# A change to a kernel

A Trainium2 kernel in Tile for eight cores. Each change is traced through the code before it is run; then its result is given, and at the end why.

## The reference

~~~python
import jax, jax.numpy as jnp
from jax import lax
import numpy as np
D_MODEL = 1024
BATCH = 1
SEQ = 2048
DEPTH = 1
CHUNK = 64
MEM_LEN = 256
D_CONV = 3 * D_MODEL // 8
CONV_K = 31
D_POOL = 3 * D_MODEL // 8
POOL_WINDOWS = (2, 4, 8, 16)
N_POOL_GROUPS = len(POOL_WINDOWS)
POOL_GROUP = D_POOL // N_POOL_GROUPS
D_MEM = D_MODEL - D_CONV - D_POOL
N_MEM_HEADS = 4
MEM_HEAD_DIM = D_MEM // N_MEM_HEADS
D_MIX = D_CONV + D_POOL + D_MEM
D_IN = 2 * D_CONV + D_POOL + D_MEM
D_FF = 11 * D_MODEL // 4
FFN_K = 3
LN_EPS = 1e-5
DEEPNORM_ALPHA = (2.0 * DEPTH) ** 0.25
DEEPNORM_BETA = (8.0 * DEPTH) ** -0.25
kernel_name = "hybrid_conv_pool_memxattn_deepnorm_encoder"
def layer_norm(x, g, b):
    xf = x.astype(jnp.float32)
    mu = jnp.mean(xf, axis=-1, keepdims=True)
    var = jnp.mean(jnp.square(xf - mu), axis=-1, keepdims=True)
    return ((xf - mu) * lax.rsqrt(var + LN_EPS) * g.astype(jnp.float32) + b.astype(jnp.float32)).astype(x.dtype)
def causal_depthwise_conv(u, w, b):
    k, c = w.shape
    y = lax.conv_general_dilated(
        u, w[:, None, :].astype(u.dtype), window_strides=(1,), padding=[(k - 1, 0)],
        dimension_numbers=("NWC", "WIO", "NWC"), feature_group_count=c)
    return y + b.astype(u.dtype)
def pool_mixer(u, w_pool, scale):
    s = u.shape[1]
    uf = u.astype(jnp.float32)
    c = jnp.cumsum(uf, axis=1)
    maxw = max(POOL_WINDOWS)
    cp = jnp.pad(c, ((0, 0), (maxw, 0), (0, 0)))
    t1 = jnp.arange(1, s + 1, dtype=jnp.float32)[:, None]
    outs = []
    for g, w in enumerate(POOL_WINDOWS):
        lo, hi = g * POOL_GROUP, (g + 1) * POOL_GROUP
        win_sum = c[:, :, lo:hi] - cp[:, maxw - w:maxw - w + s, lo:hi]
        outs.append(win_sum / jnp.minimum(t1, float(w)) - uf[:, :, lo:hi])
    d = jnp.stack(outs, axis=2).astype(u.dtype)
    y = jnp.einsum("bsgc,gcd->bsgd", d, w_pool).reshape(u.shape)
    return y * scale
def memory_cross_attention(q, mem, w_mk, w_mv):
    b, s, _ = q.shape
    m = mem.shape[1]
    qh = q.reshape(b, s, N_MEM_HEADS, MEM_HEAD_DIM)
    kh = (mem @ w_mk).reshape(b, m, N_MEM_HEADS, MEM_HEAD_DIM)
    vh = (mem @ w_mv).reshape(b, m, N_MEM_HEADS, MEM_HEAD_DIM)
    scores = jnp.einsum("bshd,bmhd->bhsm", qh, kh).astype(jnp.float32) * (MEM_HEAD_DIM ** -0.5)
    probs = jax.nn.softmax(scores, axis=-1).astype(vh.dtype)
    o = jnp.einsum("bhsm,bmhd->bshd", probs, vh)
    return o.reshape(b, s, D_MEM)
def mixer(x, mem, w_in, conv_w, conv_b, conv_ln_g, conv_ln_b, pool_w, pool_scale, w_mk, w_mv, w_out):
    h = x @ w_in
    a_val = h[..., :D_CONV]
    a_gate = h[..., D_CONV:2 * D_CONV]
    p_in = h[..., 2 * D_CONV:2 * D_CONV + D_POOL]
    q = h[..., 2 * D_CONV + D_POOL:]
    a = a_val * jax.nn.sigmoid(a_gate)
    a = causal_depthwise_conv(a, conv_w, conv_b)
    a = jax.nn.silu(layer_norm(a, conv_ln_g, conv_ln_b))
    p = pool_mixer(p_in, pool_w, pool_scale)
    mo = memory_cross_attention(q, mem, w_mk, w_mv)
    return jnp.concatenate([a, p, mo], axis=-1) @ w_out
def conv_ffn(x, w_up, ffn_conv_w, ffn_conv_b, w_down):
    u = causal_depthwise_conv(x @ w_up, ffn_conv_w, ffn_conv_b)
    g = u[..., :D_FF]
    v = u[..., D_FF:]
    return (jax.nn.silu(g) * v) @ w_down
def setup_float32(seed: int = 0) -> dict:
    key = jax.random.key(0)
    ks = jax.random.split(key, 24)
    f32 = jnp.float32
    nrm = lambda k, shape, s: jax.random.normal(k, shape, f32) * s
    L = DEPTH
    return {
        "x": nrm(ks[0], (BATCH, SEQ, D_MODEL), 1.0),
        "mem": nrm(ks[1], (BATCH, MEM_LEN, D_MODEL), 1.0),
        "ln0_g": 1.0 + nrm(ks[2], (D_MODEL,), 0.02),
        "ln0_b": nrm(ks[3], (D_MODEL,), 0.02),
        "w_in": nrm(ks[4], (L, D_MODEL, D_IN), D_MODEL ** -0.5),
        "conv_w": nrm(ks[5], (L, CONV_K, D_CONV), CONV_K ** -0.5),
        "conv_b": nrm(ks[6], (L, D_CONV), 0.02),
        "conv_ln_g": 1.0 + nrm(ks[7], (L, D_CONV), 0.02),
        "conv_ln_b": nrm(ks[8], (L, D_CONV), 0.02),
        "pool_w": nrm(ks[9], (L, N_POOL_GROUPS, POOL_GROUP, POOL_GROUP), POOL_GROUP ** -0.5),
        "pool_scale": 1.0 + nrm(ks[10], (L, D_POOL), 0.1),
        "w_mk": nrm(ks[11], (L, D_MODEL, D_MEM), D_MODEL ** -0.5),
        "w_mv": nrm(ks[12], (L, D_MODEL, D_MEM), D_MODEL ** -0.5 * DEEPNORM_BETA),
        "w_out": nrm(ks[13], (L, D_MIX, D_MODEL), D_MIX ** -0.5 * DEEPNORM_BETA),
        "ln1_g": 1.0 + nrm(ks[14], (L, D_MODEL), 0.02),
        "ln1_b": nrm(ks[15], (L, D_MODEL), 0.02),
        "w_up": nrm(ks[16], (L, D_MODEL, 2 * D_FF), D_MODEL ** -0.5),
        "ffn_conv_w": nrm(ks[17], (L, FFN_K, 2 * D_FF), FFN_K ** -0.5),
        "ffn_conv_b": nrm(ks[18], (L, 2 * D_FF), 0.02),
        "w_down": nrm(ks[19], (L, D_FF, D_MODEL), D_FF ** -0.5 * DEEPNORM_BETA),
        "ln2_g": 1.0 + nrm(ks[20], (L, D_MODEL), 0.02),
        "ln2_b": nrm(ks[21], (L, D_MODEL), 0.02),
    }
def reference_float32(x, mem, ln0_g, ln0_b, w_in, conv_w, conv_b, conv_ln_g, conv_ln_b, pool_w, pool_scale,
              w_mk, w_mv, w_out, ln1_g, ln1_b, w_up, ffn_conv_w, ffn_conv_b, w_down, ln2_g, ln2_b):
    x = layer_norm(x, ln0_g, ln0_b)
    for l in range(DEPTH):
        y = mixer(x, mem, w_in[l], conv_w[l], conv_b[l], conv_ln_g[l], conv_ln_b[l],
                  pool_w[l], pool_scale[l], w_mk[l], w_mv[l], w_out[l])
        x = layer_norm(DEEPNORM_ALPHA * x + y, ln1_g[l], ln1_b[l])
        y = conv_ffn(x, w_up[l], ffn_conv_w[l], ffn_conv_b[l], w_down[l])
        x = layer_norm(DEEPNORM_ALPHA * x + y, ln2_g[l], ln2_b[l])
    return x
_drawn_inputs = setup_float32
def setup_float32(seed=0):
    import zlib
    import numpy as np
    out = dict(_drawn_inputs(seed))
    spreads = {}
    factors = {'mem': 3.846,
     'ln0_g': 2.669,
     'ln0_b': 2.992,
     'conv_b': 7.414,
     'conv_ln_g': 40.429,
     'conv_ln_b': 44.094,
     'w_mk': 4.455,
     'w_mv': 3.731,
     'ln1_g': 2.757,
     'ln1_b': 2.748,
     'ffn_conv_b': 6.926,
     'ln2_g': 8.744,
     'ln2_b': 8.128}
    for name, (base, spread) in spreads.items():
        noise = np.random.default_rng([zlib.crc32(name.encode()), seed]).standard_normal(out[name].shape)
        drawn = base * np.exp(spread * noise) if base else spread * noise
        out[name] = __import__('jax').numpy.asarray(drawn.astype(out[name].dtype))
    for name, factor in factors.items():
        out[name] = (out[name] * factor).astype(out[name].dtype)
    return out
def setup_inputs():
    return {k: jnp.asarray(v).astype(jnp.bfloat16) for k, v in setup_float32(0).items()}
def reference(**inputs):
    out = reference_float32(**{k: v.astype(jnp.float32) for k, v in inputs.items()})
    return jax.tree.map(lambda v: v.astype(jnp.bfloat16), out)
~~~

## The kernel

This version passes the check below. Parts that the changes do not touch are left out, as marked.

~~~python
from contextlib import ExitStack
import ml_dtypes
import numpy as np
from concourse import bass, mybir
from concourse.libnrt import (
    PhysicalAddress,
    get_dma_mask_from_physical,
    logical_to_physical_core_id,
)
A = mybir.AluOpType
F = mybir.ActivationFunctionType
E = mybir.EngineType
BF = mybir.dt.bfloat16
F32 = mybir.dt.float32
AX = mybir.AxisListType
ALPHA = 2.0 ** 0.25
EPS = 1e-5
WINDOWS = (2, 4, 8, 16)
KC = 31
T = 256
HALO = 32
NW = T + HALO
# ... lines 23 to 25 left out
def _pool_tables():
# ... lines 27 to 29 left out
    for g, w in enumerate(WINDOWS):
# ... lines 31 to 45 left out
def _peer(arm, rank):
    logical = arm.logical - arm.logical % 8 + rank
    return logical_to_physical_core_id(logical, arm.node_id_4, trn_type="TRN2")
def _mask(src, dst):
    return get_dma_mask_from_physical(src, dst)
def _send(tcc, arm, rank, dst, src, sem):
    me, to = int(arm) % 128, _peer(arm, rank)
    pa = PhysicalAddress.from_phys(to)
    tcc.remote_dma(
        dst,
        src,
        remote_sem=sem,
        pid=pa.pnc,
        routing_id=pa.rid,
        dma_engine_mask=_mask(me, to),
    )
def _arrivals(arm, ranks):
    me = int(arm) % 128
    return sum(bin(_mask(_peer(arm, r), me)).count("1") for r in ranks)
def kernel(tc, ins, outs):
# ... lines 66 to 73 left out
    t_i4 = nc.inline_tensor(np.tile(np.eye(32), (4, 1)).astype(bf16), name="t_i4")
    pm = np.concatenate([np.tile(np.eye(128 // g), (g, g)) / g for g in (2, 4)], axis=1)
    t_pm = nc.inline_tensor(pm.astype(np.float32), name="t_pm")
    hm = np.ones((8, 128), np.float32)
    hm[0] = 0
    t_hm = nc.inline_tensor(hm, name="t_hm")
    ctx = ExitStack()
    cp = ctx.enter_context(tc.sbuf_pool(name="const", bufs=1))
    ev = ctx.enter_context(tc.sbuf_pool(name="work", bufs=2))
    ps = ctx.enter_context(tc.psum_pool(name="ps", bufs=8))
    pid = nc.sync.partition_id()
    def ct(shape, dt, name):
        return cp.tile(shape, dt, name=name)
    early = ExitStack()
    ep = early.enter_context(tc.sbuf_pool(name="early", bufs=1))
    def et(shape, dt, name):
        return ep.tile(shape, dt, name=name)
    x = ins["x"][0]
    xt = [et([128, 1024], BF, f"xt{i}") for i in range(2)]
    xh = et([32, 1024], BF, "xh")
    ident = ct([128, 128], BF, "ident")
    mem_t = [et([128, 1024], BF, f"mem{i}") for i in range(2)]
    wk = et([128, 8, 256], BF, "wk")
    wv = et([128, 8, 256], BF, "wv")
# ... lines 98 to 104 stand in the diff
    wo = ins["w_out"][0].rearrange("(k p) n -> k p n", p=128)
    tb0 = et([128, 4, 256], BF, "tb0")
    tb1 = et([128, 4, 128], BF, "tb1")
    tbh = et([128, 4, 256], BF, "tbh")
# ... lines 109 to 165 stand in the diff
    def load_up(b):
        t = ev.tile([128, 8, 2, 256], BF, name="wup", bufs=6)
        for h in range(2):
            nc.sync.dma_start(out=t[:, :, h, :], in_=wup_src[:, :, h, 256 * b : 256 * (b + 1)])
        wup.append(t)
    def load_down(a, b):
        nc.sync.dma_start(out=wd[:, a:b], in_=wd_src[:, a:b])
    def bank(shape=(128, 1024)):
        return ps.tile(list(shape), BF, name="pt", tag="b")
    def mmbank(shape=(128, 512)):
        return ps.tile(list(shape), F32, name="mm", tag="b")
    def finish_stats(mv, n, eps):
        nc.vector.tensor_scalar(out=mv[:n, 2:3], in0=mv[:n, 1:2], scalar1=eps, scalar2=None, op0=A.add)
        nc.gpsimd.tensor_tensor(out=mv[:n, 3:4], in0=mv[:n, 2:3], in1=half[:n], op=A.pow)
    def stats(chunks, n=128, eps=EPS):
        st = ev.tile([128, 2, 6], F32, name="st", bufs=4)
        mv = ev.tile([128, 6], F32, name="mv", bufs=4)
        for i, c in enumerate(chunks):
            nc.vector.bn_stats(out=st[:n, i], in_=c)
        nc.vector.bn_aggr(out=mv[:n, 0:2], in_=st[:n, 0 : len(chunks)])
        finish_stats(mv, n, eps)
        return mv[:n, 0:1], mv[:n, 3:4], mv
    def minus_mu_rs(mv, n=128):
        nc.vector.scalar_tensor_tensor(out=mv[:n, 4:5], in0=mv[:n, 0:1], scalar=-1.0, in1=mv[:n, 3:4], op0=A.mult, op1=A.mult)
        return mv[:n, 4:5]
# ... lines 191 to 223 stand in the diff
        for k in range(8):
            nc.tensor.transpose(p_[:, 128 * k : 128 * k + 128], mem_t[i][:, 128 * k : 128 * k + 128], ident[:])
        nc.scalar.activation(
            out=memT[:, :, 128 * i : 128 * i + 128], in_=p_[:].rearrange("p (k t) -> p k t", k=8), func=F.Copy
        )
    kT = et([128, 2, 256], BF, "kT")
    vv = et([128, 2, 256], BF, "vv")
    p_ = mmbank()
    for c in range(2):
        for k in range(8):
            nc.tensor.matmul(p_[:, 256 * c : 256 * c + 256], wk[:, k, 128 * c : 128 * c + 128], memT[:, k, :],
                             start=(k == 0), stop=(k == 7))
    nc.scalar.activation(out=kT[:].rearrange("p a b -> p (a b)"), in_=p_[:], func=F.Copy)
    for kk in range(0, 8, 2):
        p_ = bank()
        for k in (kk, kk + 1):
            o = 512 * (k - kk)
            for i in range(2):
                nc.tensor.transpose(p_[:, o + 32 + 128 * i : o + 160 + 128 * i],
                                    xn[i][:, 128 * k : 128 * k + 128], ident[:])
            nc.tensor.transpose(p_[:, o : o + 32], xhn[:, 128 * k : 128 * k + 128], ident[0:32, 0:32])
        for k in (kk, kk + 1):
            o = 512 * (k - kk)
            g_, b_ = gb("ln0", k)
            if kk % 4:
# ... lines 249 to 273 stand in the diff
    nc.vector.tensor_scalar(
        out=wT[:], in0=p_[:, 0:96].rearrange("p (q k) -> p q k", k=32)[:, :, 0:KC],
        scalar1=0.5, scalar2=None, op0=A.mult,
    )
    nc.gpsimd.tensor_tensor(
        out=Wd[:],
        in0=i4[:].unsqueeze(1).to_broadcast([128, 3 * KC, 32]),
# ... lines 281 to 301 stand in the diff
        for k in range(8):
# ... lines 303 to 321 stand in the diff
        for c in range(2):
            for hh in range(2):
                nc.tensor.matmul(S[hh][:, 256 * c : 256 * c + 256],
                                 qT[64 * hh : 64 * hh + 64, c, 128 * t : 128 * t + 128],
                                 kT[64 * hh : 64 * hh + 64, c, :], start=True, stop=True)
        sm = ev.tile([128, 4, 4], F32, name="sm")
        for hh in range(2):
            nc.vector.tensor_reduce(out=sm[:, 0, 2 * hh : 2 * hh + 2], in_=S[hh][:].rearrange("p (c m) -> p c m", c=2),
                                    axis=AX.X, op=A.max)
            nc.vector.tensor_scalar(out=sm[:, 1, 2 * hh : 2 * hh + 2], in0=sm[:, 0, 2 * hh : 2 * hh + 2], scalar1=-0.125,
                                    scalar2=None, op0=A.mult)
            for c in range(2):
                j = 2 * hh + c
                nc.scalar.activation(out=P[t][:, j, :], in_=S[hh][:, 256 * c : 256 * c + 256], func=F.Exp,
                                     scale=0.125, bias=sm[:, 1, j : j + 1], accum_out=sm[:, 2, j : j + 1])
        nc.vector.reciprocal(out=sm[:, 3, :], in_=sm[:, 2, :])
        for j in range(4):
            nc.vector.tensor_scalar(out=P[t][:, j, :], in0=P[t][:, j, :], scalar1=sm[:, 3, j : j + 1],
# ... lines 340 to 359 stand in the diff
        for q in range(3):
            nc.tensor.transpose(p_[:, 128 * q : 128 * q + 128], yT[:, q, 128 * t : 128 * t + 128], ident[:])
        mu, rs, _ = stats([p_[:, 0:384]])
# ... lines 363 to 376 stand in the diff
        for j in range(4):
            for m in range(2):
                o = 128 * (2 * j + m)
                nc.tensor.transpose(p_[:, o : o + 128], P[t][:, j, 128 * m : 128 * m + 128], ident[:])
        if t:
# ... lines 382 to 393 stand in the diff
            for hh in range(2):
                j = 2 * hh + c
                nc.tensor.matmul(p_[64 * hh : 64 * hh + 64, 256 * c : 256 * c + 256],
# ... lines 397 to 412 stand in the diff
    nc.vector.tensor_copy(out=fv[:].rearrange("p v c -> p (v c)"), in_=p_[:, 0:176])
    nc.vector.tensor_scalar(out=fv[:, :, 22:44], in0=fv[:, :, 22:44], scalar1=1.0 / ALPHA, scalar2=None, op0=A.mult)
    EPS1 = EPS / ALPHA**2
    x1T = ct([128, 8, 256], BF, "x1T")
    xn1 = [ct([128, 1024], BF, f"xn1{i}") for i in range(2)]
    zb = {}
    def out_mm(t, n, ks, start, stop):
        if start:
            zb[t, n] = mmbank()
        p_ = zb[t, n]
        for j, k in enumerate(ks):
            nc.tensor.matmul(p_[:], mixT[:, k, 128 * t : 128 * t + 128], w_out[:, k, 512 * n : 512 * n + 512],
                             start=(start and j == 0), stop=(stop and k == ks[-1]))
            if start and j == 0:
                for i in range(4):
# ... lines 428 to 441 stand in the diff
                k = 4 * n + i
                nc.tensor.transpose(p_[:, 128 * i : 128 * i + 128], xn1[t][:, 128 * k : 128 * k + 128], ident[:])
            for i in range(4):
                k = 4 * n + i
                g_, b_ = gb("ln1", k)
                dst, src = x1T[:, k, 128 * t : 128 * t + 128], p_[:, 128 * i : 128 * i + 128]
                if n == 0:
# ... lines 449 to 457 stand in the diff
    wd = lp.tile([128, 22, 1024], BF, name="wd")
    load_down(0, 6)
    u01 = ct([128, 2, 22, 2], F32, "u01")
    ulast = ct([128, 88], BF, "ulast")
    uprev = ct([128, 88], BF, "uprev")
    nc.vector.memset(uprev[:], 0.0)
    ul4 = ulast[:].rearrange("p (h i t) -> p h i t", h=2, t=2)
    NP = 6
    banks = {}
    def up_mm(i, lo, hi):
        if i not in banks:
            banks[i] = mmbank()
        w = wup[i // 2]
        for h in range(2):
            for k in (0, 4, 1, 5, 2, 6, 3, 7):
                nc.tensor.matmul(banks[i][:, 256 * h + lo : 256 * h + hi],
                                 w[:, k, h, 128 * (i % 2) : 128 * (i % 2) + 128], x1T[:, k, lo:hi],
                                 start=(k == 0), stop=(k == 7))
    def up_post(i):
        u = banks.pop(i)[:].rearrange("p (h t) -> p h t", h=2)
        nc.vector.tensor_copy(out=u01[:, :, i, :], in_=u[:, :, 0:2])
        nc.vector.tensor_copy(out=ul4[:, :, i, :], in_=u[:, :, 254:256])
        acc = []
        for h in range(2):
            c = 22 * h + i
            a = ev.tile([128, 256], F32, name=f"acc{h}", bufs=2)
            nc.scalar.activation(out=a[:], in_=u[:, h, :], func=F.Identity, scale=fv[:, 2, c : c + 1], bias=fv[:, 3, c : c + 1])
            nc.vector.scalar_tensor_tensor(out=a[:, 1:256], in0=u[:, h, 0:255], scalar=fv[:, 1, c : c + 1],
                                           in1=a[:, 1:256], op0=A.mult, op1=A.add)
            r = ev.tile([128, 256], BF, name=f"accb{h}", bufs=3)
            nc.vector.scalar_tensor_tensor(out=r[:, 2:256], in0=u[:, h, 0:254], scalar=fv[:, 0, c : c + 1],
                                           in1=a[:, 2:256], op0=A.mult, op1=A.add)
            acc.append(r)
        sg = ev.tile([128, 256], BF, name="sg", bufs=3)
# ... lines 492 to 497 stand in the diff
            load_up(6)
            load_up(7)
            load_down(6, 12)
        if i == 6:
            load_up(8)
            load_up(9)
            load_up(10)
            load_down(12, 22)
        if i < NP:
            up_mm(i, 128, 256)
        else:
            up_mm(i, 0, 256)
        up_post(i)
    with tc.collective(replica_groups=GROUPS, shared_outs=[uprev[:]], sems=1) as tcc:
        for arm in tc.SwitchCoreId([E.Pool]):
            r = arm.logical % 8
            if r < 7:
                _send(tcc, arm, r + 1, uprev[:], ulast[:], tcc.sems[0])
            else:
                tcc.wait_entry_barrier(synchronizes=[uprev[:]])
            if r > 0:
                tcc.wait_inc(tcc.sems[0], _arrivals(arm, [r - 1]), acquire=[uprev[:]])
    V = ct([128, 44, 4], F32, "V")
    fix = ct([128, 44, 2], F32, "fix")
    tmp = ct([128, 44, 2], F32, "tmp")
    nc.vector.tensor_copy(out=V[:, :, 2:4], in_=u01[:].rearrange("p h i t -> p (h i) t"))
    nc.vector.tensor_copy(out=V[:, :, 0:2], in_=uprev[:].rearrange("p (c t) -> p c t", t=2))
    def fvb(v):
        return fv[:, v, :].unsqueeze(2).to_broadcast([128, 44, 2])
    nc.vector.tensor_tensor(out=fix[:], in0=V[:, :, 0:2], in1=fvb(0), op=A.mult)
    nc.vector.tensor_tensor(out=tmp[:], in0=V[:, :, 1:3], in1=fvb(1), op=A.mult)
    nc.vector.tensor_tensor(out=fix[:], in0=fix[:], in1=tmp[:], op=A.add)
    nc.vector.tensor_tensor(out=tmp[:], in0=V[:, :, 2:4], in1=fvb(2), op=A.mult)
    nc.vector.tensor_tensor(out=fix[:], in0=fix[:], in1=tmp[:], op=A.add)
    nc.vector.tensor_tensor(out=fix[:], in0=fix[:], in1=fvb(3), op=A.add)
# ... lines 533 to 591 stand in the diff
                    if i == 0:
                        tcc.wait_entry_barrier(synchronizes=[every[i][:]])
# ... lines 594 to 602 stand in the diff
~~~

## The check

Each version is built for the chip and then run in the instruction-level simulator with its race detector on. The run must end, and the outputs must be finite and agree with the reference within bounds. A version can fail by a data race, a semaphore race, a deadlock, NaN or inf, wrong values, a read of memory that it has not written, or a refusal by the build. The simulator fills memory that was never written with NaN and refuses most reads of bytes that still belong to an earlier tile. Tile gives a tile its slot at its first write; tiles of one tag take their slots in the order in which the code first writes them, while other ready work may be reordered; a deadlock over slots is found when the kernel is built.

## Change 1, to the kernel above

~~~diff
--- before.py
+++ after.py
@@ -98,7 +98,8 @@
     w_in = et([128, 8, 1408], BF, "w_in")
     wi = ins["w_in"][0].rearrange("(k p) n -> p k n", p=128)
     hmask = ct([128, 1], F32, "hmask")
-    vec = et([48, 128], BF, "vec")
+    vecA = et([16, 128], BF, "vecA")
+    vecB = et([28, 128], BF, "vecB")
     cw = et([32, 384], BF, "cw")
     i4 = et([128, 32], BF, "i4")
     w_out = et([128, 8, 1024], BF, "w_out")
@@ -109,57 +110,53 @@
     wp = et([96, 6, 128], BF, "wp")
     fvec = et([44, 4, 128], BF, "fvec")
     pmat = ct([128, 256], F32, "pmat")
+    def small(eng, dst, nm):
+        src = ins[nm][:] if nm.startswith("ln0") else ins[nm][0]
+        eng.dma_start(out=dst, in_=src.rearrange("(r f) -> r f", f=128))
+    wiv = lambda a, b, lo, hi: nc.sync.dma_start(out=w_in[:, a:b, lo:hi], in_=wi[:, a:b, lo:hi])
+    vrow = {"ln0_g": 0, "ln0_b": 8, "ln1_g": 0, "ln1_b": 8, "conv_b": 16, "conv_ln_g": 19, "conv_ln_b": 22, "pool_scale": 25}
     nc.scalar.dma_start(out=ident[:], in_=t_id[:, :])
     nc.scalar.dma_start(out=mem_t[0][:], in_=ins["mem"][0, 0:128, :])
     for i in range(2):
         nc.sync.dma_start(out=xt[i][:], in_=x[bass.ds(pid * 256 + 128 * i, 128), :])
     nc.sync.dma_start(out=xh[:], in_=x[bass.ds((pid * 256 + 2016) % 2048, 32), :])
+    for nm in ("ln0_g", "ln0_b"):
+        small(nc.scalar, vecA[vrow[nm] : vrow[nm] + 8, :], nm)
     nc.sync.dma_start(out=mem_t[1][:], in_=ins["mem"][0, 128:256, :])
     nc.sync.dma_start(out=wk[:], in_=ins["w_mk"][0].rearrange("(k p) n -> p k n", p=128))
+    nc.scalar.dma_start(out=cw[:KC, :], in_=ins["conv_w"][0])
+    nc.sync.dma_start(out=i4[:], in_=t_i4[:, :])
     for k in range(0, 8, 2):
-        nc.sync.dma_start(out=w_in[:, k : k + 2, 0:768], in_=wi[:, k : k + 2, 0:768])
+        wiv(k, k + 2, 0, 768)
+    for nm, n in (("conv_b", 3), ("conv_ln_g", 3), ("conv_ln_b", 3), ("pool_scale", 3), ("ln1_g", 8), ("ln1_b", 8)):
+        small(nc.sync, vecB[vrow[nm] : vrow[nm] + n, :], nm)
+    nc.sync.dma_start(out=hmask[:], in_=t_hm[bass.ds(pid, 1), :].rearrange("o p -> p o"))
+    wiv(0, 8, 1152, 1408)
     nc.sync.dma_start(out=wv[:], in_=ins["w_mv"][0].rearrange("(k p) n -> p k n", p=128))
-    nc.sync.dma_start(out=w_in[:, :, 1152:1408], in_=wi[:, :, 1152:1408])
-    nc.sync.dma_start(out=w_in[:, :, 768:1152], in_=wi[:, :, 768:1152])
-    nc.sync.dma_start(out=hmask[:], in_=t_hm[bass.ds(pid, 1), :].rearrange("o p -> p o"))
+    wiv(0, 8, 768, 1152)
     nc.sync.dma_start(
         out=tb0[:].rearrange("p g t -> p (g t)"),
         in_=t_b0[bass.ds((pid + 7) // 8 * 128, 128), :],
     )
     nc.sync.dma_start(out=tb1[:].rearrange("p g t -> p (g t)"), in_=t_b1[:, :])
     nc.sync.dma_start(out=tbh[:].rearrange("p g t -> p (g t)"), in_=t_bh[:, :])
+    pw = ins["pool_w"][0]
+    for slot, g, lo, n, at in (
+        (0, 0, 0, 96, 0), (1, 1, 0, 32, 96), (2, 1, 32, 64, 0),
+        (3, 2, 0, 64, 64), (4, 2, 64, 32, 0), (5, 3, 0, 96, 32),
+    ):
+        nc.sync.dma_start(out=wp[:, slot, at : at + n], in_=pw[g, :, lo : lo + n])
     nc.sync.dma_start(out=w_out[:, 3:8], in_=wo[3:8].rearrange("k p n -> p k n"))
     nc.sync.dma_start(out=w_out[:, 0], in_=wo[0])
     nc.sync.dma_start(out=w_out[32:128, 1], in_=wo[1][0:96])
     nc.sync.dma_start(out=w_out[0:32, 1], in_=wo[1][96:128])
     nc.sync.dma_start(out=w_out[64:128, 2], in_=wo[2][0:64])
     nc.sync.dma_start(out=w_out[0:64, 2], in_=wo[2][64:128])
-    row = 0
-    vrow = {}
-    for nm, n in (
-        ("ln0_g", 8), ("ln0_b", 8), ("ln1_g", 8), ("ln1_b", 8),
-        ("conv_b", 3), ("conv_ln_g", 3), ("conv_ln_b", 3), ("pool_scale", 3),
-    ):
-        src = ins[nm][:] if nm.startswith("ln0") else ins[nm][0]
-        nc.gpsimd.dma_start(out=vec[row : row + n, :], in_=src.rearrange("(r f) -> r f", f=128))
-        vrow[nm] = row
-        row += n
-    nc.gpsimd.dma_start(out=cw[:KC, :], in_=ins["conv_w"][0])
-    nc.gpsimd.dma_start(out=i4[:], in_=t_i4[:, :])
+    nc.sync.dma_start(out=fvec[:, 0:3, :], in_=ins["ffn_conv_w"][0].rearrange("k (c f) -> c k f", f=128))
+    nc.sync.dma_start(out=fvec[:, 3, :], in_=ins["ffn_conv_b"][0].rearrange("(c f) -> c f", f=128))
     half = ct([128, 1], F32, "half")
     nc.vector.memset(half[:], -0.5)
     nc.vector.memset(wp[:], 0.0)
-    rows = {}
-    for nm in ("ln1_g", "ln1_b", "ln2_g", "ln2_b"):
-        rows[nm] = ct([128, 1024], BF, "row_" + nm)
-        nc.sync.dma_start(out=rows[nm][:], in_=ins[nm][0].partition_broadcast(128))
-    rowp = {}
-    for nm in ("ln2_g", "ln2_b"):
-        for G in (2, 4):
-            w, n = 1024 // G, 128 // G
-            rowp[nm, G] = ct([128, w], BF, f"row_{nm}_{G}")
-            for q in range(G):
-                nc.vector.tensor_copy(out=rowp[nm, G][n * q : n * q + n, :], in_=rows[nm][n * q : n * q + n, w * q : w * q + w])
     wup_src = ins["w_up"][0].rearrange("(k p) (h n) -> p k h n", p=128, h=2)
     wd_src = ins["w_down"][0].rearrange("(k p) n -> p k n", p=128)
     wup = []
@@ -191,33 +188,31 @@
     def normalize(dst, src, mu, rs):
         nc.vector.tensor_scalar(out=dst, in0=src, scalar1=mu, scalar2=rs, op0=A.subtract, op1=A.mult)
     def gb(nm, k):
-        return (v_t[:, vrow[nm + "_g"] + k : vrow[nm + "_g"] + k + 1], v_t[:, vrow[nm + "_b"] + k : vrow[nm + "_b"] + k + 1])
-    v_t = ct([128, 48], F32, "v_t")
+        v = v_a if nm == "ln0" else v_t
+        return (v[:, vrow[nm + "_g"] + k : vrow[nm + "_g"] + k + 1], v[:, vrow[nm + "_b"] + k : vrow[nm + "_b"] + k + 1])
+    v_a = ct([128, 16], F32, "v_a")
+    v_t = ct([128, 28], F32, "v_t")
     vr = ct([128, 3, 3], F32, "vr")
     wT = ct([128, 3, KC], BF, "wT")
     Wd = et([128, 3 * KC, 32], BF, "Wd")
     fv = ct([128, 4, 44], F32, "fv")
+    region = ctx.enter_context(ExitStack())
+    region.enter_context(tc.manual_schedule(engines={E.PE, E.Pool}))
     warm = bank()
-    for _ in range(24):
+    for _ in range(40):
         nc.tensor.transpose(warm[:, 0:128], ident[:], ident[:])
     xn = [et([128, 1024], BF, f"xn{i}") for i in range(2)]
     xhn = et([32, 1024], BF, "xhn")
     x0T = et([128, 8, NW], BF, "x0T")
-    sq = et([32, 1024], BF, "sq")
-    hs = et([32, 8], F32, "hs")
-    for i in range(2):
-        mu, rs, _ = stats([xt[i][:, 0:512], xt[i][:, 512:1024]])
-        if i == 0:
-            nc.scalar.activation(out=sq[:], in_=xh[:], func=F.Copy, accum_out=hs[:, 0:1])
-            nc.scalar.activation(out=hs[:, 1:2], in_=hs[:, 0:1], func=F.Copy, scale=-1.0 / 1024)
-            nc.scalar.activation(out=sq[:], in_=xh[:], func=F.Square, bias=hs[:, 1:2], accum_out=hs[:, 2:3])
-        normalize(xn[i][:], xt[i][:], mu, rs)
-    nc.vector.tensor_scalar(out=hs[:, 3:4], in0=hs[:, 2:3], scalar1=1.0 / 1024, scalar2=EPS, op0=A.mult, op1=A.add)
-    nc.gpsimd.tensor_tensor(out=hs[:, 4:5], in0=hs[:, 3:4], in1=half[:32], op=A.pow)
-    nc.vector.tensor_scalar(out=xhn[:], in0=xh[:], scalar1=hs[:, 1:2], scalar2=hs[:, 4:5], op0=A.add, op1=A.mult)
+    lay = [(xt[0], xn[0], 128), (xt[1], xn[1], 128), (xh, xhn, 32)]
+    st0 = []
+    for src, dst, n in lay:
+        st0.append(stats([src[:n, 0:512], src[:n, 512:1024]], n))
+    for (src, dst, n), (mu, rs, _) in zip(lay, st0):
+        normalize(dst[:n, :], src[:n, :], mu, rs)
     p_ = bank()
-    nc.tensor.transpose(p_[:, 0:44], vec[0:44, :], ident[0:44, 0:44])
-    nc.vector.tensor_copy(out=v_t[:, 0:44], in_=p_[:, 0:44])
+    nc.tensor.transpose(p_[:, 0:16], vecA[:], ident[0:16, 0:16])
+    nc.vector.tensor_copy(out=v_a[:], in_=p_[:, 0:16])
     memT = et([128, 8, 256], BF, "memT")
     for i in range(2):
         p_ = bank()
@@ -249,25 +244,6 @@
                 nc.vector.tensor_scalar(out=x0T[:, k, :], in0=p_[:, o : o + NW], scalar1=g_, scalar2=b_, op0=A.mult, op1=A.add)
             else:
                 nc.scalar.activation(out=x0T[:, k, :], in_=p_[:, o : o + NW], func=F.Identity, scale=g_, bias=b_)
-    a2T = et([128, 3, NW], BF, "a2T")
-    gl = [mmbank() for _ in range(6)]
-    for n, k in enumerate((0, 2, 1, 3, 4, 6, 5, 7)):
-        for c in (3, 0, 4, 1, 5, 2):
-            nc.tensor.matmul(gl[c][:, :NW], w_in[:, k, 128 * c : 128 * c + 128], x0T[:, k, :], start=(n == 0), stop=(n == 7))
-    for q in range(3):
-        tg = ev.tile([128, NW], BF, name="tg")
-        nc.scalar.activation(out=tg[:], in_=gl[3 + q][:, :NW], func=F.Tanh, scale=0.5)
-        nc.vector.scalar_tensor_tensor(out=a2T[:, q, :], in0=tg[:], scalar=1.0, in1=gl[q][:, :NW], op0=A.add, op1=A.mult)
-    nc.vector.tensor_scalar(out=a2T[:, :, 0:HALO], in0=a2T[:, :, 0:HALO], scalar1=hmask[:, 0:1], scalar2=None, op0=A.mult)
-    cb = vrow["conv_b"]
-    for q in range(3):
-        for j in range(4):
-            i = (j - q) % 4
-            nc.vector.tensor_copy(
-                out=vr[32 * j : 32 * j + 32, :, q],
-                in_=v_t[32 * i : 32 * i + 32, cb : cb + 9].rearrange("p (v q) -> p v q", q=3)[:, :, q],
-            )
-    nc.vector.tensor_scalar(out=v_t[:, 41:44], in0=v_t[:, 41:44], scalar1=1.0 / ALPHA, scalar2=None, op0=A.mult)
     p_ = bank()
     for q in range(3):
         nc.tensor.transpose(p_[:, 32 * q : 32 * q + KC], cw[0:KC, 128 * q : 128 * q + 128], ident[0:KC, 0:KC])
@@ -281,21 +257,16 @@
         in1=wT[:].rearrange("p q k -> p (q k)").unsqueeze(2).to_broadcast([128, 3 * KC, 32]),
         op=A.mult,
     )
-    pw = ins["pool_w"][0]
-    for slot, g, lo, n, at in (
-        (0, 0, 0, 96, 0), (1, 1, 0, 32, 96), (2, 1, 32, 64, 0),
-        (3, 2, 0, 64, 64), (4, 2, 64, 32, 0), (5, 3, 0, 96, 32),
-    ):
-        nc.gpsimd.dma_start(out=wp[:, slot, at : at + n], in_=pw[g, :, lo : lo + n])
-    nc.gpsimd.dma_start(out=fvec[:, 0:3, :], in_=ins["ffn_conv_w"][0].rearrange("k (c f) -> c k f", f=128))
-    nc.gpsimd.dma_start(out=fvec[:, 3, :], in_=ins["ffn_conv_b"][0].rearrange("(c f) -> c f", f=128))
-    nc.gpsimd.dma_start(out=pmat[:], in_=t_pm[:, :])
-    p_ = mmbank()
-    for c in range(2):
-        for k in range(8):
-            nc.tensor.matmul(p_[:, 256 * c : 256 * c + 256], memT[:, k, 128 * c : 128 * c + 128], wv[:, k, :],
-                             start=(k == 0), stop=(k == 7))
-    nc.scalar.activation(out=vv[:].rearrange("p a b -> p (a b)"), in_=p_[:], func=F.Copy)
+    a2T = et([128, 3, NW], BF, "a2T")
+    gl = [mmbank() for _ in range(6)]
+    for n, k in enumerate((0, 2, 1, 3, 4, 6, 5, 7)):
+        for c in (3, 0, 4, 1, 5, 2):
+            nc.tensor.matmul(gl[c][:, :NW], w_in[:, k, 128 * c : 128 * c + 128], x0T[:, k, :], start=(n == 0), stop=(n == 7))
+    for q in range(3):
+        tg = ev.tile([128, NW], BF, name="tg")
+        nc.scalar.activation(out=tg[:], in_=gl[3 + q][:, :NW], func=F.Tanh, scale=0.5)
+        nc.vector.scalar_tensor_tensor(out=a2T[:, q, :], in0=tg[:], scalar=1.0, in1=gl[q][:, :NW], op0=A.add, op1=A.mult)
+    nc.vector.tensor_scalar(out=a2T[:, :, 0:HALO], in0=a2T[:, :, 0:HALO], scalar1=hmask[:, 0:1], scalar2=None, op0=A.mult)
     qT = et([128, 2, 256], BF, "qT")
     p_ = mmbank()
     for c in range(2):
@@ -303,19 +274,25 @@
             nc.tensor.matmul(p_[:, 256 * c : 256 * c + 256], w_in[:, k, 1152 + 128 * c : 1280 + 128 * c],
                              x0T[:, k, HALO:], start=(k == 0), stop=(k == 7))
     nc.scalar.activation(out=qT[:].rearrange("p a b -> p (a b)"), in_=p_[:], func=F.Copy)
-    mixT = et([128, 8, 256], BF, "mixT")
-    cbk = [mmbank() for _ in range(3)]
-    for k in range(KC):
-        for i in range(4):
-            for q in range(3):
-                j = (i + q) % 4
-                nc.tensor.matmul(cbk[q][32 * j : 32 * j + 32, 0:256],
-                                 Wd[32 * i : 32 * i + 32, q * KC + k, :],
-                                 a2T[32 * i : 32 * i + 32, q, 2 + k : 2 + k + 256],
-                                 start=(k == 0), stop=(k == KC - 1), tile_position=(32 * i, 32 * j))
-    yT = et([128, 3, 256], BF, "yT")
+    p_ = mmbank()
+    for c in range(2):
+        for k in range(8):
+            nc.tensor.matmul(p_[:, 256 * c : 256 * c + 256], memT[:, k, 128 * c : 128 * c + 128], wv[:, k, :],
+                             start=(k == 0), stop=(k == 7))
+    nc.scalar.activation(out=vv[:].rearrange("p a b -> p (a b)"), in_=p_[:], func=F.Copy)
+    p_ = bank()
+    nc.tensor.transpose(p_[:, 0:28], vecB[:], ident[0:28, 0:28])
+    nc.vector.tensor_copy(out=v_t[:], in_=p_[:, 0:28])
+    cb = vrow["conv_b"]
     for q in range(3):
-        nc.scalar.activation(out=yT[:, q, :], in_=cbk[q][:, 0:256], func=F.Identity, bias=vr[:, 0, q : q + 1])
+        for j in range(4):
+            i = (j - q) % 4
+            nc.vector.tensor_copy(
+                out=vr[32 * j : 32 * j + 32, :, q],
+                in_=v_t[32 * i : 32 * i + 32, cb : cb + 9].rearrange("p (v q) -> p v q", q=3)[:, :, q],
+            )
+    ps_ = vrow["pool_scale"]
+    nc.vector.tensor_scalar(out=v_t[:, ps_ : ps_ + 3], in0=v_t[:, ps_ : ps_ + 3], scalar1=1.0 / ALPHA, scalar2=None, op0=A.mult)
     P = [et([128, 4, 256], BF, f"P{t}") for t in range(2)]
     for t in range(2):
         S = [mmbank() for _ in range(2)]
@@ -340,20 +317,28 @@
                                     scalar2=1.0 / ALPHA, op0=A.mult, op1=A.mult)
     dummy = et([1, 2], F32, "dummy")
     nc.scalar.activation(out=dummy[:, 0:1], in_=sm[0:1, 2, 3:4], func=F.Silu)
+    mixT = et([128, 8, 256], BF, "mixT")
+    cbk = [mmbank() for _ in range(3)]
+    for k in range(KC):
+        for i in range(4):
+            for q in range(3):
+                j = (i + q) % 4
+                nc.tensor.matmul(cbk[q][32 * j : 32 * j + 32, 0:256],
+                                 Wd[32 * i : 32 * i + 32, q * KC + k, :],
+                                 a2T[32 * i : 32 * i + 32, q, 2 + k : 2 + k + 256],
+                                 start=(k == 0), stop=(k == KC - 1), tile_position=(32 * i, 32 * j))
+    yT = et([128, 3, 256], BF, "yT")
+    for q in range(3):
+        nc.scalar.activation(out=yT[:, q, :], in_=cbk[q][:, 0:256], func=F.Identity, bias=vr[:, 0, q : q + 1])
     pp = [et([128, 384], BF, f"pp{t}") for t in range(2)]
     ph = et([128, 96], BF, "ph")
-    for t in range(2):
+    def pool_in(t):
         p_ = mmbank()
         for k in range(8):
             nc.tensor.matmul(p_[:, 0:384], x0T[:, k, HALO + 128 * t : HALO + 128 * t + 128], w_in[:, k, 768:1152],
                              start=(k == 0), stop=(k == 7))
         nc.scalar.activation(out=pp[t][:], in_=p_[:, 0:384], func=F.Copy)
-    p_ = mmbank()
-    for k in range(8):
-        for g in range(4):
-            nc.tensor.matmul(p_[32 * g : 32 * g + 32, 0:96], x0T[:, k, 0:HALO], w_in[:, k, 768 + 96 * g : 864 + 96 * g],
-                             start=(k == 0), stop=(k == 7), tile_position=(0, 32 * g))
-    nc.vector.tensor_scalar(out=ph[:], in0=p_[:, 0:96], scalar1=hmask[:, 0:1], scalar2=None, op0=A.mult)
+    pool_in(0)
     yn = []
     for t in range(2):
         p_ = bank()
@@ -363,14 +348,13 @@
         y_ = ev.tile([128, 384], BF, name="yn")
         normalize(y_[:], p_[:, 0:384], mu, rs)
         yn.append(y_)
-    dT = et([96, 4, 256], BF, "dT")
-    for g in range(4):
-        p_ = mmbank()
-        nc.tensor.matmul(p_[0:96, 0:256], pp[0][:, 96 * g : 96 * g + 96], tb0[:, g, :], start=True, stop=False)
-        nc.tensor.matmul(p_[0:96, 128:256], pp[1][:, 96 * g : 96 * g + 96], tb1[:, g, :], start=False, stop=False,
-                         skip_group_check=True)
-        nc.tensor.matmul(p_[0:96, 0:256], ph[:], tbh[:, g, :], start=False, stop=True)
-        nc.vector.tensor_copy(out=dT[:, g, :], in_=p_[0:96, 0:256])
+    pool_in(1)
+    p_ = mmbank()
+    for k in range(8):
+        for g in range(4):
+            nc.tensor.matmul(p_[32 * g : 32 * g + 32, 0:96], x0T[:, k, 0:HALO], w_in[:, k, 768 + 96 * g : 864 + 96 * g],
+                             start=(k == 0), stop=(k == 7), tile_position=(0, 32 * g))
+    nc.vector.tensor_scalar(out=ph[:], in0=p_[:, 0:96], scalar1=hmask[:, 0:1], scalar2=None, op0=A.mult)
     PT = et([128, 8, 256], BF, "PT")
     for t in range(2):
         p_ = bank()
@@ -382,12 +366,22 @@
             nc.vector.tensor_copy(out=PT[:, :, 128 * t : 128 * t + 128], in_=p_[:].rearrange("p (j t) -> p j t", j=8))
         else:
             nc.scalar.activation(out=PT[:, :, 128 * t : 128 * t + 128], in_=p_[:].rearrange("p (j t) -> p j t", j=8), func=F.Copy)
-    for c, parts in enumerate((((0, 0), (1, 1)), ((2, 1), (3, 2)), ((4, 2), (5, 3)))):
+    dT = et([96, 4, 256], BF, "dT")
+    for g in range(4):
         p_ = mmbank()
-        for n, (slot, g) in enumerate(parts):
-            nc.tensor.matmul(p_[:, 0:256], wp[:, slot, :], dT[:, g, :], start=(n == 0), stop=(n == 1))
-        nc.scalar.activation(out=mixT[:, 3 + c, :], in_=p_[:, 0:256], func=F.Copy,
-                             scale=v_t[:, vrow["pool_scale"] + c : vrow["pool_scale"] + c + 1])
+        nc.tensor.matmul(p_[0:96, 0:256], pp[0][:, 96 * g : 96 * g + 96], tb0[:, g, :], start=True, stop=False)
+        nc.tensor.matmul(p_[0:96, 128:256], pp[1][:, 96 * g : 96 * g + 96], tb1[:, g, :], start=False, stop=False,
+                         skip_group_check=True)
+        nc.tensor.matmul(p_[0:96, 0:256], ph[:], tbh[:, g, :], start=False, stop=True)
+        nc.vector.tensor_copy(out=dT[:, g, :], in_=p_[0:96, 0:256])
+    for t in range(2):
+        p2 = bank()
+        for q in range(3):
+            nc.tensor.transpose(p2[:, 128 * q : 128 * q + 128], yn[t][:, 128 * q : 128 * q + 128], ident[:])
+        for q in range(3):
+            nc.scalar.activation(out=mixT[:, q, 128 * t : 128 * t + 128], in_=p2[:, 128 * q : 128 * q + 128], func=F.Silu,
+                                 scale=vr[:, 1, q : q + 1], bias=vr[:, 2, q : q + 1])
+    nc.gpsimd.tensor_scalar(out=w_out[:, 0:3], in0=w_out[:, 0:3], scalar1=1.0 / ALPHA, scalar2=None, op0=A.mult)
     p_ = mmbank()
     for c in range(2):
         for m in range(2):
@@ -397,16 +391,22 @@
                                  vv[:, m, 128 * c + 64 * hh : 128 * c + 64 * hh + 64], PT[:, 2 * j + m, :],
                                  start=(m == 0), stop=(m == 1))
     nc.vector.tensor_copy(out=mixT[:, 6:8, :].rearrange("p a b -> p (a b)"), in_=p_[:])
-    for t in range(2):
-        p2 = bank()
-        for q in range(3):
-            nc.tensor.transpose(p2[:, 128 * q : 128 * q + 128], yn[t][:, 128 * q : 128 * q + 128], ident[:])
-        for q in range(3):
-            nc.scalar.activation(out=mixT[:, q, 128 * t : 128 * t + 128], in_=p2[:, 128 * q : 128 * q + 128], func=F.Silu,
-                                 scale=vr[:, 1, q : q + 1], bias=vr[:, 2, q : q + 1])
-    nc.gpsimd.tensor_scalar(out=w_out[:, 0:3], in0=w_out[:, 0:3], scalar1=1.0 / ALPHA, scalar2=None, op0=A.mult)
+    for c, parts in enumerate((((0, 0), (1, 1)), ((2, 1), (3, 2)), ((4, 2), (5, 3)))):
+        p_ = mmbank()
+        for n, (slot, g) in enumerate(parts):
+            nc.tensor.matmul(p_[:, 0:256], wp[:, slot, :], dT[:, g, :], start=(n == 0), stop=(n == 1))
+        nc.scalar.activation(out=mixT[:, 3 + c, :], in_=p_[:, 0:256], func=F.Copy,
+                             scale=v_t[:, vrow["pool_scale"] + c : vrow["pool_scale"] + c + 1])
     for b in range(6):
         load_up(b)
+    nc.sync.dma_start(out=pmat[:], in_=t_pm[:, :])
+    rows = {}
+    for nm in ("ln2_g", "ln2_b"):
+        for G in (2, 4):
+            w, n = 1024 // G, 128 // G
+            rows[nm, G] = ct([128, w], BF, f"row_{nm}_{G}")
+            for q in range(G):
+                nc.sync.dma_start(out=rows[nm, G][n * q : n * q + n, :], in_=ins[nm][0][w * q : w * q + w].partition_broadcast(n))
     p_ = bank()
     for v in range(4):
         nc.tensor.transpose(p_[:, 44 * v : 44 * v + 44], fvec[:, v, :], ident[0:44, 0:44])
@@ -428,14 +428,13 @@
                     nc.tensor.matmul(p_[:, 128 * i : 128 * i + 128],
                                      x0T[:, 4 * n + i, HALO + 128 * t : HALO + 128 * t + 128], ident[:],
                                      start=False, stop=False, skip_group_check=True)
-    for t in range(2):
-        for n in range(2):
-            out_mm(t, n, (3, 4, 5, 6, 7, 0, 1, 2), True, True)
+    def ln1(t):
         z = [zb[t, n] for n in range(2)]
         mu, rs, mv = stats([z[0][:], z[1][:]], eps=EPS1)
         nmr = minus_mu_rs(mv)
         normalize(xn1[t][:, 0:512], z[0][:], mu, rs)
         nc.scalar.activation(out=xn1[t][:, 512:1024], in_=z[1][:], func=F.Identity, scale=rs, bias=nmr)
+    def ln1_T(t):
         for n in range(2):
             p_ = bank()
             for i in range(4):
@@ -449,9 +448,16 @@
                     nc.vector.tensor_scalar(out=dst, in0=src, scalar1=g_, scalar2=b_, op0=A.mult, op1=A.add)
                 else:
                     nc.scalar.activation(out=dst, in_=src, func=F.Identity, scale=g_, bias=b_)
-    x1 = xn1[1]
-    nc.gpsimd.tensor_tensor(out=x1[:], in0=x1[:], in1=rows["ln1_g"][:], op=A.mult)
-    nc.gpsimd.tensor_tensor(out=x1[:], in0=x1[:], in1=rows["ln1_b"][:], op=A.add)
+    order = (3, 4, 5, 6, 7, 0, 1, 2)
+    for n in range(2):
+        out_mm(0, n, order, True, True)
+    ln1(0)
+    out_mm(1, 0, order, True, True)
+    out_mm(1, 1, order[:5], True, False)
+    ln1_T(0)
+    out_mm(1, 1, order[5:], False, True)
+    ln1(1)
+    region.close()
     early.close()
     lp = ctx.enter_context(tc.sbuf_pool(name="late", bufs=1, reuse_waits="tile"))
     hT = lp.tile([128, 22, 256], BF, name="hT")
@@ -492,6 +498,8 @@
         nc.scalar.activation(out=sg[:, 2:256], in_=acc[0][:, 2:256], func=F.Silu)
         nc.gpsimd.tensor_tensor(out=hT[:, i, 2:256], in0=sg[:, 2:256], in1=acc[1][:, 2:256], op=A.mult)
     for i in range(NP):
+        if i == 3:
+            ln1_T(1)
         up_mm(i, 0, 128)
     for i in range(22):
         if i == 2:
@@ -533,59 +541,35 @@
     sgx = ct([128, 22, 2], F32, "sgx")
     nc.scalar.activation(out=sgx[:], in_=fix[:, 0:22, :], func=F.Silu)
     nc.vector.tensor_tensor(out=hT[:, :, 0:2], in0=sgx[:], in1=fix[:, 22:44, :], op=A.mult)
-    PIECES = ((128, 1), (64, 2), (32, 4), (0, 4))
+    PIECES = ((192, 2), (128, 2), (64, 2), (32, 4), (0, 4))
     every = [lp.tile([128, 8, 1024 // G], BF, name=f"every{i}") for i, (_, G) in enumerate(PIECES)]
-    ot = [lp.tile([128, 1024 // G], BF, name=f"ot{i}") for i, (_, G) in enumerate(PIECES)]
     ov = out[0].rearrange("(r t) d -> t r d", r=8)
-    def down(i):
-        t0, G = PIECES[i]
-        n, w = 128 // G, 1024 // G
-        if G == 1:
-            z = lp.tile([128, 1024], F32, name="z")
-            zz = [z[:, 512 * c : 512 * c + 512] for c in range(2)]
-            for c in range(2):
-                p_ = mmbank()
-                for k in range(22):
-                    nc.tensor.matmul(p_[:], hT[:, k, t0 : t0 + 128], wd[:, k, 512 * c : 512 * c + 512],
-                                     start=(k == 0), stop=(k == 21))
-                nc.vector.tensor_tensor(out=zz[c], in0=x1[:, 512 * c : 512 * c + 512], in1=p_[:], op=A.add)
-            mu, rs, _ = stats(zz, eps=EPS1)
-            zz = [z[:]]
-            gr, br = rows["ln2_g"], rows["ln2_b"]
-        else:
-            p_ = mmbank()
-            for k in range(22):
-                for c in range(G):
-                    nc.tensor.matmul(p_[n * c : n * c + n, 0:w], hT[:, k, t0 : t0 + n], wd[:, k, w * c : w * c + w],
-                                     start=(k == 0), stop=(k == 21), tile_position=(0, n * c))
-                if k == 0:
-                    for m in range(w // 128):
-                        for c in range(G):
-                            nc.tensor.matmul(p_[n * c : n * c + n, 128 * m : 128 * m + 128],
-                                             x1T[:, c * w // 128 + m, t0 : t0 + n], ident[:], start=False, stop=False,
-                                             tile_position=(0, n * c), skip_group_check=True)
-            st = ev.tile([128, 6], F32, name="st2")
-            mv = ev.tile([128, 8], F32, name="mv2")
-            nc.vector.bn_stats(out=st[:], in_=p_[:, 0:w])
-            nc.vector.bn_aggr(out=mv[:, 0:2], in_=st[:])
-            nc.vector.scalar_tensor_tensor(out=mv[:, 1:2], in0=mv[:, 0:1], scalar=mv[:, 0:1], in1=mv[:, 1:2], op0=A.mult, op1=A.add)
-            c_ = mmbank()
-            o = 128 * (G // 4)
-            nc.tensor.matmul(c_[:, 0:2], pmat[:, o : o + 128], mv[:, 0:2], start=True, stop=True)
-            nc.vector.tensor_copy(out=mv[:, 2:4], in_=c_[:, 0:2])
-            nc.vector.scalar_tensor_tensor(out=mv[:, 4:5], in0=mv[:, 2:3], scalar=mv[:, 2:3], in1=mv[:, 3:4], op0=A.mult, op1=A.subtract)
-            nc.vector.tensor_scalar(out=mv[:, 5:6], in0=mv[:, 4:5], scalar1=-1.0, scalar2=EPS1, op0=A.mult, op1=A.add)
-            nc.gpsimd.tensor_tensor(out=mv[:, 6:7], in0=mv[:, 5:6], in1=half[:], op=A.pow)
-            mu, rs = mv[:, 2:3], mv[:, 6:7]
-            zz = [p_[:, 0:w]]
-            gr, br = rowp["ln2_g", G], rowp["ln2_b", G]
-        zg = lp.tile([128, w], F32, name=f"zg{i}")
-        nc.vector.scalar_tensor_tensor(out=zg[:], in0=zz[0], scalar=mu, in1=gr[:], op0=A.subtract, op1=A.mult)
-        nc.vector.scalar_tensor_tensor(out=ot[i][:], in0=zg[:], scalar=rs, in1=br[:], op0=A.mult, op1=A.add)
+    pz = {}
+    def down_stats(i):
+        G = PIECES[i][1]
+        st = ev.tile([128, 6], F32, name="st2")
+        mv = ev.tile([128, 8], F32, name="mv2")
+        nc.vector.bn_stats(out=st[:], in_=pz[i][:, 0 : 1024 // G])
+        nc.vector.bn_aggr(out=mv[:, 0:2], in_=st[:])
+        nc.vector.scalar_tensor_tensor(out=mv[:, 1:2], in0=mv[:, 0:1], scalar=mv[:, 0:1], in1=mv[:, 1:2], op0=A.mult, op1=A.add)
+        return mv
+    def down_norm(i, mv):
+        G = PIECES[i][1]
+        w = 1024 // G
+        c_ = mmbank()
+        o = 128 * (G // 4)
+        nc.tensor.matmul(c_[:, 0:2], pmat[:, o : o + 128], mv[:, 0:2], start=True, stop=True)
+        nc.vector.tensor_copy(out=mv[:, 2:4], in_=c_[:, 0:2])
+        nc.vector.scalar_tensor_tensor(out=mv[:, 4:5], in0=mv[:, 2:3], scalar=mv[:, 2:3], in1=mv[:, 3:4], op0=A.mult, op1=A.subtract)
+        nc.vector.tensor_scalar(out=mv[:, 5:6], in0=mv[:, 4:5], scalar1=-1.0, scalar2=EPS1, op0=A.mult, op1=A.add)
+        nc.gpsimd.tensor_tensor(out=mv[:, 6:7], in0=mv[:, 5:6], in1=half[:], op=A.pow)
+        zg = ev.tile([128, w], F32, name=f"zg{G}", bufs=1)
+        nc.vector.scalar_tensor_tensor(out=zg[:], in0=pz[i][:, 0:w], scalar=mv[:, 2:3], in1=rows["ln2_g", G][:], op0=A.subtract, op1=A.mult)
+        nc.vector.scalar_tensor_tensor(out=every[i][:, 0], in0=zg[:], scalar=mv[:, 6:7], in1=rows["ln2_b", G][:], op0=A.mult, op1=A.add)
     with tc.collective(replica_groups=GROUPS, shared_outs=[e[:] for e in every], sems=len(PIECES), stream="down") as tcc:
-        for i, (t0, G) in enumerate(PIECES):
+        def gather(i):
+            t0, G = PIECES[i]
             n, w = 128 // G, 1024 // G
-            down(i)
             for arm in tc.SwitchCoreId([E.Pool, E.SP, E.Activation]):
                 r = arm.logical % 8
                 if r == 0:
@@ -594,9 +578,30 @@
                     tcc.wait_inc(tcc.sems[i], _arrivals(arm, range(1, 8)), acquire=[every[i][:]])
                     for c in range(G):
                         eng = (nc.sync, nc.scalar)[c % 2]
-                        dst = ov[t0 : t0 + n, :, w * c : w * c + w]
-                        eng.dma_start(out=dst[:, 0:1], in_=ot[i][n * c : n * c + n].unsqueeze(1))
-                        eng.dma_start(out=dst[:, 1:8], in_=every[i][n * c : n * c + n, 1:8])
+                        eng.dma_start(out=ov[t0 : t0 + n, :, w * c : w * c + w], in_=every[i][n * c : n * c + n])
                 else:
-                    _send(tcc, arm, 0, every[i][:, r], ot[i][:], tcc.sems[i])
+                    _send(tcc, arm, 0, every[i][:, r], every[i][:, 0], tcc.sems[i])
+        mv = None
+        for i, (t0, G) in enumerate(PIECES):
+            n, w = 128 // G, 1024 // G
+            pz[i] = p_ = mmbank()
+            with tc.manual_schedule(engines={E.PE, E.DVE}):
+                for k in range(22):
+                    for c in range(G):
+                        nc.tensor.matmul(p_[n * c : n * c + n, 0:w], hT[:, k, t0 : t0 + n], wd[:, k, w * c : w * c + w],
+                                         start=(k == 0), stop=(k == 21), tile_position=(0, n * c))
+                    if k == 0:
+                        for m in range(w // 128):
+                            for c in range(G):
+                                nc.tensor.matmul(p_[n * c : n * c + n, 128 * m : 128 * m + 128],
+                                                 x1T[:, c * w // 128 + m, t0 : t0 + n], ident[:], start=False, stop=False,
+                                                 tile_position=(0, n * c), skip_group_check=True)
+                    if k == 11 and i:
+                        down_norm(i - 1, mv)
+                mv = down_stats(i)
+            if i:
+                gather(i - 1)
+        with tc.manual_schedule(engines={E.PE, E.DVE}):
+            down_norm(len(PIECES) - 1, mv)
+        gather(len(PIECES) - 1)
     ctx.close()
~~~

### Trace

1. The hunks in order.
   - `vec` is split into `vecA` [16,128] and `vecB` [28,128].
   - The small loads move from the gpsimd queue to sync and scalar. `vrow` becomes a literal, and the six `wp` loads move up into the load section. The `rows`/`rowp` block goes.
   - `v_t` shrinks to 28 columns and `v_a` is new. `tc.manual_schedule` on PE and Pool opens. The halo statistics use `stats` with n=32.
   - The GLU, q, v, conv, pool and attention blocks are reordered, taking PSUM tag `b` (8 slots).
   - `out_mm`/`ln1`/`ln1_T` are split, and `ln1_T(1)` runs inside the `NP` loop at i == 3.
   - The down phase has five pieces. Each core's own result lands in `every[i][:, 0]`, and stats and norm are pipelined under PE/DVE manual schedules.

2. Do the new rows of `vecA`, `vecB` and `vrow` fit? `vecA`: ln0_g in 0..7, ln0_b in 8..15, all 16 rows written before the transpose with `ident[0:16, 0:16]`. `vecB`: ln1_g 0..7, ln1_b 8..15, conv_b 16..18, conv_ln_g 19..21, conv_ln_b 22..24, pool_scale 25..27, so 28 rows filled. `gb` picks `v_a` for ln0 and `v_t` otherwise. The `vr` copy reads `cb : cb + 9` = 16..24, and the 1/ALPHA scale covers 25..27. The names and rows agree.

3. `wp` is the tile with moved writes. Who writes it, and in what order? In the version before, `nc.vector.memset(wp[:], 0.0)` stood ahead of `nc.gpsimd.dma_start(out=wp[:, slot, at : at + n], in_=pw[g, :, lo : lo + n])`: zero first, then the blocks. In the new text the loop `nc.sync.dma_start(out=wp[:, slot, at : at + n], in_=pw[g, :, lo : lo + n])` stands ahead of the w_out loads. The unchanged lines `half = ct(...)`, `nc.vector.memset(half[:], -0.5)` and `nc.vector.memset(wp[:], 0.0)` follow it. The old later loop is deleted in the hunk after `wT`.

4. Running those writes: slot 0 gets columns 0..95 from group 0, slot 1 columns 96..127, slot 2 columns 0..63, slot 3 columns 64..127, slot 4 columns 0..31, slot 5 columns 32..127. Then the memset covers all of [96, 6, 128]. The overlap is a write after a write on the same tile, and dependencies are tracked in the order traced, so the DVE memset waits for all six DMAs and then clears them. No race arises, and no later printed line writes `wp`. DVE is not in the manual set of the first region, but a reordering cannot break a data dependency. At the reader, `nc.tensor.matmul(p_[:, 0:256], wp[:, slot, :], dT[:, g, :], ...)`, every weight is zero.

5. How far does that zero travel? `mixT[:, 3 + c, :]` for c = 0..2 is zero times `pool_scale`, so the 384 pool channels vanish from the mixer. The result stays finite. Rough size: `x0T` has spread about 2.7, so p_in and the window differences are near 2.5 to 3, and `pool_w` keeps that scale. Through `w_out` (0.59/32 per entry) 384 channels give about 3 × 0.61 × 0.59, roughly 1. The conv branch, with gain near 40, gives about 10, and the residual about 3. The missing term is thus near a tenth of z before the first norm, and it stays in x1 and the FFN. That is well above bf16 rounding, though the check's bounds are not stated. Remaining places can fail sooner.

6. Does the in-order PE stream deadlock over PSUM slots? Up to the GLU each bank but `warm`, which no engine reads, is drained by DVE or ScalarE from data already available; `gl` holds six, and the wT bank before it is drained by `wT`. Its drains need only Tanh and the DVE product, so q, v and the `vecB` bank follow. S takes two per t; `cbk` takes three, drained by ScalarE into `yT`. `vr` is written before that, from the `vecB` bank earlier on PE. `pool_in(0)`, two `yT` banks, `pool_in(1)` and the halo bank drain without later PE work. No wait points forward.

7. And around `out_mm`? Banks zb[0,0], zb[0,1], zb[1,0], zb[1,1] make four, then `ln1_T(0)` takes two; `ln1(0)` needs only the first two zb. zb[1,1] is finished by `out_mm(1, 1, order[5:], False, True)` after `ln1_T(0)`, six slots at most. In the `NP` loop three up banks open, `ln1_T(1)` takes two, and three more open: eight at most, and zb[1,*] is released by `ln1(1)`, which needs no later PE work. It closes by count.

8. Is `x1T` written before it is read? `up_mm(i, 0, 128)` reads columns of t = 0, written by `ln1_T(0)`. Columns 128..255 come from `ln1_T(1)` at i == 3, ahead of `up_mm(i, 128, 256)`. `early.close()` precedes `ln1_T(1)`, but its operands `xn1`, `x1T`, `ident` and `v_t` are from the const pool.

9. Pool in order: three `finish_stats` powers, `Wd`, two more powers from `yn`, the `w_out` scale, then `ln1` powers. Each waits for DVE, DMA or earlier PE work. `half` is set before the first. `mv` and `st` have four buffers, and only three are held by `st0`; the fourth and fifth users find earlier ones readable and released.

10. The down phase. `PIECES` covers 192..255, 128..191, 64..127, 32..63, 0..31. For G = 2, n = 64 and w = 512, which is one bank of 512 fp32. `pmat` offset is 0 for G = 2 and 128 for G = 4, matching the table. `down_norm(i - 1, mv)` sits at k == 11 of piece i, before `down_stats(i)`, and needs one `c_` bank; three slots are live at a time. `zg` and `mv2` rotate within program order.

11. Is the local write to `every[i][:, 0]` free of the arrivals? Peers send to `every[i][:, r]`, r = 1..7, so the bytes differ, and core 0 stores after `wait_inc`. On cores 1..7 the source is slice 0, which no peer addresses. `rows` G-variants are filled by DMA at `n * q`, before first use.

12. Weighing: nothing printed stops the build or the run, and no unordered access appeared. The certain fault is the `wp` memset, which on every schedule follows the loads it used to precede. The outputs should be finite but lack the pool branch, a shift of about a tenth in the first residual sum. The forecast is wrong values; the remaining doubt is whether the bounds catch that size.

Verdict before the run: it gives wrong values (chance of passing: 5 in 100).

### Result

The version gave wrong values.

~~~text
AssertionError: relative error 9.284546e-02 > 2e-2
assert 0.09284545666912743 < 0.02
~~~

## Why change 1 failed

Another version passed the same check. Against the failing version:

~~~diff
--- before.py
+++ after.py
@@ -140,6 +140,7 @@
     )
     nc.sync.dma_start(out=tb1[:].rearrange("p g t -> p (g t)"), in_=t_b1[:, :])
     nc.sync.dma_start(out=tbh[:].rearrange("p g t -> p (g t)"), in_=t_bh[:, :])
+    nc.vector.memset(wp[:], 0.0)
     pw = ins["pool_w"][0]
     for slot, g, lo, n, at in (
         (0, 0, 0, 96, 0), (1, 1, 0, 32, 96), (2, 1, 32, 64, 0),
@@ -156,7 +157,6 @@
     nc.sync.dma_start(out=fvec[:, 3, :], in_=ins["ffn_conv_b"][0].rearrange("(c f) -> c f", f=128))
     half = ct([128, 1], F32, "half")
     nc.vector.memset(half[:], -0.5)
-    nc.vector.memset(wp[:], 0.0)
     wup_src = ins["w_up"][0].rearrange("(k p) (h n) -> p k h n", p=128, h=2)
     wd_src = ins["w_down"][0].rearrange("(k p) n -> p k n", p=128)
     wup = []
~~~

The change moves the `pool_w` loads up into the load section. The loop `nc.sync.dma_start(out=wp[:, slot, at : at + n], in_=pw[g, :, lo : lo + n])` now stands above the unmoved `nc.vector.memset(wp[:], 0.0)`. In the kernel before, the memset came first and the gpsimd loads much later.

Tile derives write-after-write dependencies from the order of the code, so the memset waits for the six loads and then clears all of `wp`. No later printed line writes `wp`. Both matmuls of each pool chunk, `wp[:, slot, :]` against `dT[:, g, :]`, therefore give zero, and `mixT[:, 3 + c, :]` is zero for c = 0, 1, 2. The 384 pool channels drop out of the mixer. Every value stays finite, and the check reports a relative error of 9.28e-2 against 2e-2.

The repair puts the same memset before the loop and deletes the late one. The blocks then land on zeros, and the columns outside them stay zero, as the two-part accumulation needs. This cures the fault: the moved line is the only difference and that version passed.

The rule comes from the code's order together with Tile's dependency tracking. A chip would compute the same wrong result, since the ordered program itself erases the weights; not run on one.

The trace in hindsight. Steps 3 and 4 decided it: the memset now follows the loads and nothing rewrites `wp`. Step 5's rough "near a tenth" is an estimate for the first residual sum, not for the output; the message gives 9.28e-2 there.

No step that the verdict rests on is false. Step 7's "six slots at most" counts zb[0,0], zb[0,1], zb[1,0], zb[1,1] and the two banks of `ln1_T(0)`. The `fvec` bank and earlier tag `b` tiles lie outside that count, but their drains need no later PE work, so its conclusion stands. One figure in step 5 is too high: the rows of `x` are drawn independently, so with p_in near 2.7 the window differences spread by 2.7 times the root of 1 - 1/w, about 1.9 for w = 2 to 2.6 for w = 16, not 2.5 to 3. The order of size is unchanged.

The passing version keeps the code of steps 6 to 11 unchanged, so its pass settles those doubts for the simulator. No second fault was named.

To carry over. When loads into a tile are moved earlier, check that the fill which clears the whole tile still stands before them in the code: ordered the other way, Tile keeps the order faithfully and the fill erases the data.
